# A change to a kernel

A Trainium2 kernel in Tile for eight cores. Each change is traced through the code before it is run; then its result is given, and at the end why.

## The inputs

From the reference program:

~~~python
D_MODEL = 1024
BATCH = 1
SEQ = 1024
DEPTH = 1
CTX_LEN = 256
GRID_W = 64
D_CONV = 1024
CONV_W = 3
N_HEADS = 8
DK = 64
DV = 128
D_MLSTM = N_HEADS * DV
D_FF = 4 * D_MODEL
CHUNK = 128
N_DIR = 2
N_BRANCH = 2
EPS = 1e-6
STATE_SPLITS = (N_HEADS * DK, D_MLSTM, N_DIR * N_HEADS, N_DIR * N_HEADS)
REST_SPLITS = (N_HEADS * DK, D_MLSTM, D_CONV, D_CONV, D_CONV, N_BRANCH * D_MODEL)
COL_SPLITS = STATE_SPLITS + REST_SPLITS
D_IN = sum(COL_SPLITS)
N_STATE_COLS = sum(STATE_SPLITS)
COL_OFFSETS = tuple(np.cumsum(COL_SPLITS)[:-1].tolist())
STATE_OFFSETS = tuple(np.cumsum(STATE_SPLITS)[:-1].tolist())
F_GATE_OFFSET = N_HEADS * DK + D_MLSTM + N_DIR * N_HEADS
kernel_name = "hybrid_conv_mlstm_prefix_dit"
_drawn_inputs = setup_float32
def setup_float32(seed: int = 0) -> dict:
    key = jax.random.key(0)
    ks = jax.random.split(key, 20)
    def nrm(k, shape, s):
        return jax.random.normal(k, shape, jnp.float32) * s
    b_in = nrm(ks[7], (DEPTH, D_IN), 0.02)
    b_in = b_in.at[:, F_GATE_OFFSET:F_GATE_OFFSET + N_DIR * N_HEADS].add(
        jnp.tile(jnp.linspace(3.0, 6.0, N_HEADS), N_DIR))
    return {
        "x": nrm(ks[0], (BATCH, SEQ, D_MODEL), 1.0),
        "c": nrm(ks[1], (BATCH, D_MODEL), 1.0),
        "ctx": nrm(ks[2], (BATCH, CTX_LEN, D_MODEL), 1.0),
        "c_ctx": nrm(ks[3], (D_MODEL,), 1.0),
        "w_mod": nrm(ks[4], (DEPTH, D_MODEL, 6 * D_MODEL), 0.5 * D_MODEL ** -0.5),
        "b_mod": nrm(ks[5], (DEPTH, 6 * D_MODEL), 0.02),
        "norm1_w": 1.0 + nrm(ks[6], (DEPTH, D_MODEL), 0.02),
        "w_in": nrm(ks[8], (DEPTH, D_MODEL, D_IN), D_MODEL ** -0.5),
        "b_in": b_in,
        "conv_w": nrm(ks[9], (DEPTH, CONV_W, D_CONV), 0.5),
        "mlstm_norm_w": 1.0 + nrm(ks[10], (DEPTH, D_MLSTM), 0.02),
        "w_conv_out": nrm(ks[11], (DEPTH, D_CONV, D_MODEL), D_CONV ** -0.5),
        "w_mlstm_out": nrm(ks[12], (DEPTH, D_MLSTM, D_MODEL), D_MLSTM ** -0.5),
        "w_out": nrm(ks[13], (DEPTH, D_MODEL, D_MODEL), D_MODEL ** -0.5),
        "norm2_w": 1.0 + nrm(ks[14], (DEPTH, D_MODEL), 0.02),
        "w_ff1": nrm(ks[15], (DEPTH, D_MODEL, D_FF), D_MODEL ** -0.5),
        "w_ff2": nrm(ks[16], (DEPTH, D_FF, D_MODEL), D_FF ** -0.5),
        "final_norm_w": 1.0 + nrm(ks[17], (D_MODEL,), 0.02),
    }
def setup_float32(seed=0):
    import zlib
    import numpy as np
    out = dict(_drawn_inputs(seed))
    spreads = {}
    factors = {'ctx': 24.792,
     'c_ctx': 27.344,
     'norm1_w': 6.798,
     'mlstm_norm_w': 64.0,
     'norm2_w': 48.784,
     'final_norm_w': 8.045,
     'w_mlstm_out': 3.082}
    for name, (base, spread) in spreads.items():
        noise = np.random.default_rng([zlib.crc32(name.encode()), seed]).standard_normal(out[name].shape)
        drawn = base * np.exp(spread * noise) if base else spread * noise
        out[name] = __import__('jax').numpy.asarray(drawn.astype(out[name].dtype))
    for name, factor in factors.items():
        out[name] = (out[name] * factor).astype(out[name].dtype)
    return out
def setup_inputs():
    return {k: jnp.asarray(v).astype(jnp.bfloat16) for k, v in setup_float32(0).items()}
~~~

## The kernel

This version passes the check below. Parts that the changes do not touch are left out, as marked.

~~~python
from contextlib import ExitStack
from concourse import bass, mybir
from concourse.libnrt import PhysicalAddress, get_dma_mask_from_physical, logical_to_physical_core_id
from concourse.kernels.custom_comms.mesh import tile_mesh_allgather_device, tile_mesh_alltoall_device
F32 = mybir.dt.float32
BF16 = mybir.dt.bfloat16
ACT = mybir.ActivationFunctionType
ALU = mybir.AluOpType
P = 128
T = 1024
D = 1024
KD = 8
EPS = 1e-6
BIG = -1.0e30
GROUPS = [list(range(8))]
# ... lines 16 to 24 left out
def kernel(tc, ins, outs):
# ... lines 26 to 30 left out
    pid = nc.partition_id()
    with ExitStack() as es:
# ... lines 33 to 37 left out
        cst = pool("cst")
        big = pool("big")
        wp = pool("wp", 5)
        rot = pool("rot", 2)
        sm = pool("sm", 2)
        dram = es.enter_context(tc.tile_pool(name="dram", bufs=1, space=bass.MemoryType.DRAM))
        ps_mm = es.enter_context(tc.psum_pool(name="ps_mm", bufs=4))
        ps_tr = es.enter_context(tc.psum_pool(name="ps_tr", bufs=2))
        ps_sm = es.enter_context(tc.psum_pool(name="ps_sm", bufs=2))
# ... lines 47 to 50 left out
        def smt(shape, dt=F32, name="sm"):
            return ps_sm.tile(shape, dt, name=name, tag="sm")
        cv = cst.tile([16, P], BF16, name="cv")
        wmod1 = big.tile([P, KD, 2, P], BF16, name="wmod1", tag="wmod1")
        wm_v = w_mod.rearrange("(k p) (s d) -> p k s d", p=P, d=D)
        for s in range(2):
            nc.sync.dma_start(out=wmod1[:, :, s, :], in_=wm_v[:, :, s, bass.ds(pid * P, P)])
        nc.scalar.dma_start(out=cv[0:8, :], in_=c.rearrange("o (k p) -> (o k) p", p=P))
        nc.scalar.dma_start(out=cv[8:16, :], in_=c_ctx.rearrange("(k p) -> k p", p=P))
        bi_v = b_in[:, 2080:8224].rearrange("o (s d) -> o s d", d=D)
# ... lines 61 to 63 left out
        nc.scalar.dma_start(out=br[:, 64:128], in_=b_in[:, bass.ds(pid * 64, 64)])
        nc.scalar.dma_start(out=br[:, 128:256], in_=b_in[:, bass.ds(pid * P + 512, P)])
        nc.scalar.dma_start(out=bg[:], in_=b_in[:, 1536:1568])
        nc.scalar.dma_start(out=br[:, 0:64], in_=b_in[:, bass.ds(pid * 64 + 1568, 64)])
        nc.scalar.dma_start(out=br[:, 260:388], in_=b_in[:, bass.ds(pid * P + 2080, P)])
        xst = big.tile([P, 10, D], BF16, name="xst", tag="xst")
# ... lines 70 to 72 left out
        wr0 = big.tile([P, KD, 388], BF16, name="wr0", tag="wr0")
        wg = big.tile([P, KD, 32], BF16, name="wg")
        wmrg = big.tile([P, KD, 2, P], BF16, name="wmrg", tag="wmrg")
        wcv = big.tile([P, KD, 3, P], BF16, name="wcv", tag="wcv")
        wi_v = w_in.rearrange("(k p) n -> p k n", p=P)
        w6 = w_in[:, 2080:8224].rearrange("(k p) (s d) -> p k s d", p=P, d=D)
        load_x(0)
        load_x(1)
        nc.sync.dma_start(out=wr0[:, :, 64:128], in_=wi_v[:, :, bass.ds(pid * 64, 64)])
# ... lines 82 to 89 stand in the diff
                 for hf in range(2) for kq in range(4)]
        wts = []
        slots = [wp.tile([P, KD, 512], BF16, name=f"ws{i}", tag=f"ws{i}", bufs=1)[:] for i in range(5)]
        def stream(n=1):
            for _ in range(n):
                if len(wts) < len(srcs):
                    t = slots[len(wts) % NSLOT]
                    nc.sync.dma_start(out=t, in_=srcs[len(wts)])
                    wts.append(t)
        identf = cst.tile([P, P], F32, name="identf")
        nc.gpsimd.memset(identf[:], 0.0)
        nc.gpsimd.affine_select(out=identf[:], in_=identf[:], compare_op=ALU.not_equal, fill=1.0, base=0,
                                pattern=[[-1, P]], channel_multiplier=1)
        identb = cst.tile([P, P], BF16, name="identb")
        nc.gpsimd.tensor_copy(out=identb[:], in_=identf[:])
        onesb = cst.tile([1, P], BF16, name="onesb")
        nc.gpsimd.memset(onesb[:], 1.0)
# ... lines 107 to 109 left out
        bm_v = b_mod.rearrange("o (s d) -> o s d", d=D)
        nc.gpsimd.dma_start(out=bm_row[:], in_=bm_v[:, 0:2, bass.ds(pid * P, P)])
        vec = cst.tile([23, P], BF16, name="vec")
        nc.gpsimd.dma_start(out=vec[0:8, :], in_=ins["norm1_w"][:, :].rearrange("o (k p) -> (o k) p", p=P))
        nc.gpsimd.dma_start(out=vec[8:16, :], in_=ins["norm2_w"][:, :].rearrange("o (k p) -> (o k) p", p=P))
        nc.gpsimd.dma_start(out=vec[16:19, :], in_=ins["conv_w"][0])
        nc.gpsimd.dma_start(out=vec[19:20, :], in_=ins["mlstm_norm_w"][:, :])
        nc.gpsimd.dma_start(out=vec[20:23, :], in_=bi_v[0, 1:4, bass.ds(pid * P, P)])
        def rsqrt(dst, ss, n, scale):
            t = sm.tile([P, n], F32, name="rs_t", tag="rs_t")
            nc.gpsimd.tensor_scalar(out=t[:], in0=ss, scalar1=scale, scalar2=EPS, op0=ALU.mult, op1=ALU.add)
            nc.gpsimd.tensor_tensor(out=dst, in0=t[:], in1=halfneg[:, 0:n], op=ALU.pow)
        ps_v = trt([P, 16], BF16, name="ps_v")
        nc.tensor.transpose(ps_v[:], cv[:], identb[0:16, 0:16])
# ... lines 124 to 128 left out
        nc.vector.tensor_scalar(out=hv[:], in0=ct[:], scalar1=0.5, scalar2=None, op0=ALU.mult)
        st = cst.tile([P, 2, KD], BF16, name="st")
# ... lines 131 to 136 left out
        m1_last = nc.tensor.matmul(ps_m1[:], lhsT=onesb[:, 0:2], rhs=bm_row[:].rearrange("o s d -> o (s d)"), start=False, stop=True)
# ... lines 138 to 140 left out
        tile_mesh_allgather_device(tc, m1r[:], m1s[:], "R a f -> S (R a) f", replica_groups=GROUPS)
        nc.gpsimd.dma_start(out=bmg[:], in_=bi_v[:, 4:6, bass.ds(pid * P, P)])
        bm2_row = cst.tile([1, 4, P], BF16, name="bm2_row")
        nc.gpsimd.dma_start(out=bm2_row[:], in_=bm_v[:, 2:6, bass.ds(pid * P, P)])
        gate_dma = nc.sync.dma_start(out=wg[:], in_=wi_v[:, :, 1536:1568])
        tc.add_manual_dep(gate_dma.ins, m1_last.ins.name, mybir.DependencyInfo(mybir.DependencyClass.Sync, mybir.DependencyReason.DATA))
        nc.sync.dma_start(out=wr0[:, :, 0:64], in_=wi_v[:, :, bass.ds(pid * 64 + 1568, 64)])
        load_x(2)
        load_x(3)
        nc.sync.dma_start(out=wr0[:, :, 260:388], in_=w6[:, :, 0, bass.ds(pid * P, P)])
        for i in range(4, 10):
            load_x(i)
        for s in range(3):
            nc.sync.dma_start(out=wcv[:, :, s, :], in_=w6[:, :, 1 + s, bass.ds(pid * P, P)])
        for s in range(2):
            nc.sync.dma_start(out=wmrg[:, :, s, :], in_=w6[:, :, 4 + s, bass.ds(pid * P, P)])
        wmod2 = big.tile([P, KD, 4, P], BF16, name="wmod2", tag="wmod2")
        for s in range(4):
            nc.sync.dma_start(out=wmod2[:, :, s, :], in_=wm_v[:, :, 2 + s, bass.ds(pid * P, P)])
        xo = big.tile([P, D], BF16, name="xo")
        nc.sync.dma_start(out=xo[:], in_=x[bass.ds(pid * P, P), :])
        fw = cst.tile([P, D], BF16, name="fw")
        nc.sync.dma_start(out=fw[:], in_=ins["final_norm_w"][:].rearrange("(o d) -> o d", o=1).to_broadcast([P, D]))
        stream(5)
        zsb = big.tile([P, 4096], BF16, name="zsb", tag="zsb")[:, 0:3840].rearrange("p (i b c) -> p i b c", i=10, b=2)
        qT = big.tile([P, 8, P], BF16, name="qT", tag="m2")
# ... lines 167 to 169 left out
                                pattern=[[1, P]], channel_multiplier=1)
        onesf = cst.tile([64, P], F32, name="onesf")
        nc.gpsimd.memset(onesf[:], 1.0)
        hsel = cst.tile([1, 2, P], F32, name="hsel")
        nc.gpsimd.memset(hsel[:], 0.0)
# ... lines 175 to 188 stand in the diff
        MR = cst.tile([1, 2, 2, 32], F32, name="MR")
        nc.gpsimd.memset(MR[:], 0.0)
# ... lines 191 to 199 stand in the diff
        def sumsq(i):
            junk = rot.tile([P, D], BF16, name="junk", tag="junk", bufs=1)
            nc.scalar.activation(junk[:], xst[:, i, :], ACT.Square, accum_out=ss[:, i:i + 1])
        def tok_T(i):
            tp = trt([P, KD, P], BF16, name="tp")
            for k in range(KD):
                nc.tensor.transpose(tp[:, k], xst[:, i, k * P:(k + 1) * P], identb[:])
            if i % 3 == 2:
                nc.scalar.copy(out=xT[:, :, i * P:(i + 1) * P], in_=tp[:])
            else:
                nc.vector.tensor_copy(out=xT[:, :, i * P:(i + 1) * P], in_=tp[:])
        for i in range(2):
            tok_T(i)
# ... lines 213 to 218 stand in the diff
        nc.vector.tensor_copy(out=vt[:], in_=ps_w[:])
        nc.vector.tensor_copy(out=wr0[:, :, 256:260],
                              in_=wg[:].rearrange("p k (g h) -> p k g h", h=8)[:, :, :, bass.ds(pid, 1)].rearrange("p k g h -> p k (g h)"))
        nc.vector.tensor_copy(out=br[:, 256:260],
                              in_=bg[:].rearrange("p (g h) -> p g h", h=8)[:, :, bass.ds(pid, 1)].rearrange("p g h -> p (g h)"))
        nc.vector.tensor_scalar(out=wr0[:, :, 64:128], in0=wr0[:, :, 64:128], scalar1=0.125, scalar2=None, op0=ALU.mult)
        nc.vector.tensor_scalar(out=br[:, 64:128], in0=br[:, 64:128], scalar1=0.125, scalar2=None, op0=ALU.mult)
        ps_mt = smt([P, 2, 16], name="ps_mt")
        for s in range(2):
            nc.tensor.matmul(ps_mt[:, s], lhsT=m1r[:, s * P:(s + 1) * P], rhs=identf[0:16, 0:16], start=True, stop=True)
# ... lines 229 to 231 left out
        for a in range(2):
            nc.vector.scalar_tensor_tensor(out=scl[:, a], in0=modc[:, 1, :, a], scalar=1.0, in1=vt[:, 0:8],
                                           op0=ALU.add, op1=ALU.mult)
# ... lines 235 to 239 left out
        for a, dst, go, lo in ((1, wc, 192, 64), (0, wx, 256, 0)):
            gf = sm.tile([P, KD, 4], F32, name="gf", tag="gf")
            nc.vector.tensor_mul(out=gf[:], in0=wr0[:, :, 256:260], in1=scl[:, a, :].unsqueeze(2).to_broadcast([P, KD, 4]))
            nc.vector.tensor_copy(out=dst[:, :, go:go + 4], in_=gf[:])
            nc.vector.tensor_sub(out=dst[:, :, go + 4:go + 8], in0=gf[:], in1=dst[:, :, go:go + 4])
            for k in range(KD):
                nc.vector.tensor_scalar(out=dst[:, k, 0:256 - lo], in0=wr0[:, k, lo:256], scalar1=scl[:, a, k:k + 1], scalar2=None, op0=ALU.mult)
        cb = []
        for a, lo, hi in ((1, 64, 260), (0, 0, 388)):
            pc = mmt([P, 388], name="pcb")
            for k in range(KD):
                nc.tensor.matmul(pc[:, lo:hi], lhsT=shb[:, 0, k, a:a + 1].to_broadcast([P, P]), rhs=wr0[:, k, lo:hi], start=(k == 0), stop=False)
            for k in range(KD):
                nc.tensor.matmul(pc[:, 256:260], lhsT=shb[:, 1, k, a:a + 1].to_broadcast([P, P]), rhs=wr0[:, k, 256:260], start=False, stop=False)
            nc.tensor.matmul(pc[:, lo:hi], lhsT=onesb[:], rhs=br[:, lo:hi], start=False, stop=True)
            t = cst.tile([P, hi - lo], F32, name=f"cb{a}")
            nc.scalar.copy(out=t[:], in_=pc[:, lo:hi])
            cb.insert(0, t)
        cbx, cbc = cb
        for k in range(KD):
            nc.vector.tensor_scalar(out=wx[:, k, 264:392], in0=wr0[:, k, 260:388], scalar1=scl[:, 0, k:k + 1], scalar2=None, op0=ALU.mult)
        graw = cst.tile([P, 10, 8], F32, name="graw")
        to1 = big.tile([P, 8, P], BF16, name="to1")
        def proj_in(i):
            psA = mmt([P, 392], name="psA")
            r = rstd[:, i:i + 1]
            if i < 2:
                for k in range(KD):
                    nc.tensor.matmul(psA[:, 64:264], lhsT=xT[:, k, i * P:(i + 1) * P], rhs=wc[:, k, :], start=(k == 0), stop=(k == 7))
                nc.vector.scalar_tensor_tensor(out=zsb[:, i, 0, 64:128], in0=psA[:, 64:128], scalar=r, in1=cbc[:, 0:64], op0=ALU.mult, op1=ALU.add)
                nc.vector.scalar_tensor_tensor(out=zsb[:, i, 1, 0:128], in0=psA[:, 128:256], scalar=r, in1=cbc[:, 64:192], op0=ALU.mult, op1=ALU.add)
                nc.vector.tensor_copy(out=graw[:, i, :], in_=psA[:, 256:264])
                return
            for k in range(KD):
                nc.tensor.matmul(psA[:], lhsT=xT[:, k, i * P:(i + 1) * P], rhs=wx[:, k, :], start=(k == 0), stop=(k == 7))
            nc.vector.tensor_copy(out=graw[:, i, :], in_=psA[:, 256:264])
            nc.vector.scalar_tensor_tensor(out=zsb[:, i, :, 0:128], in0=psA[:, 0:256].rearrange("p (b c) -> p b c", b=2), scalar=r,
                                           in1=cbx[:, 0:256].rearrange("p (b c) -> p b c", b=2), op0=ALU.mult, op1=ALU.add)
            tt = sm.tile([P, P], F32, name="tt", tag="tt")
            nc.vector.scalar_tensor_tensor(out=tt[:], in0=psA[:, 264:392], scalar=r, in1=cbx[:, 260:388], op0=ALU.mult, op1=ALU.add)
# ... lines 280 to 283 left out
        def qk_T(g):
            tq = trt([P, 2, 4, P], BF16, name="tq")
            for n in range(4):
                nc.tensor.transpose(tq[:, 0, n], zsb[:, 2 + 4 * g + n, 0, 0:128], identb[:])
            for n in range(4):
                nc.tensor.transpose(tq[:, 1, n], zsb[:, 2 + 4 * g + n, 0, 64:192], identb[:])
            nc.vector.tensor_copy(out=qT[0:64, 4 * g:4 * g + 4, :], in_=tq[0:64, 0])
            nc.scalar.copy(out=kqT[:, 4 * g:4 * g + 4, :], in_=tq[:, 1])
        for i in range(4, 7):
# ... lines 293 to 304 stand in the diff
        proj_in(4)
        tok_T(6)
        proj_in(5)
        tok_T(7)
        q_copy(0)
# ... lines 310 to 314 left out
        slots += [wl1[:, 0, :, 0:512], wl1[:, 1, :, 0:512]]
        stream(2)
        proj_in(8)
        qk_T(0)
        pcc = smt([P, 3], name="pcc")
        for s in range(3):
            for k in range(KD):
                nc.tensor.matmul(pcc[:, s:s + 1], lhsT=wcv[:, k, s, :], rhs=shb[:, 0, k, 0:1], start=(k == 0), stop=(k == 7))
        cc3 = cst.tile([P, 3], F32, name="cc3")
        nc.vector.tensor_add(out=cc3[:], in0=pcc[:], in1=vt[:, 20:23])
        for k in range(KD):
            nc.vector.tensor_scalar(out=wcv[:, k], in0=wcv[:, k], scalar1=scl[:, 0, k:k + 1], scalar2=None, op0=ALU.mult)
        snd_ag = big.tile([P, 8, 3, P], BF16, name="snd_ag")
        rcv_ag = big.tile([P, 8, 3, P], BF16, name="rcv_ag")
        rB = big.tile([P, 2, 512], F32, name="rB", tag="rB")
        conv_ps = {}
        def rstd_rows(hh):
            pr = mmt([P, 4, P], name="pr")
            for n in range(4):
                for v in range(2):
                    nc.tensor.matmul(pr[:, n], lhsT=rh[:, v, hh * 4 + n:hh * 4 + n + 1].to_broadcast([P, P]), rhs=identb[:],
                                     start=(v == 0), stop=(v == 1))
            nc.scalar.copy(out=rB[:, hh], in_=pr[:].rearrange("p n t -> p (n t)"))
        def conv_mm(hh, s):
            pc = mmt([P, 512], name="pc")
            for k in range(KD):
                nc.tensor.matmul(pc[:], lhsT=wcv[:, k, s, :], rhs=xT[:, k, 256 + hh * 512:256 + hh * 512 + 512], start=(k == 0), stop=(k == 7))
            t = rot.tile([P, 512], BF16, name="ct", tag=f"ct{s}")
            nc.vector.tensor_mul(out=t[:], in0=pc[:], in1=rB[:, hh])
            conv_ps[hh, s] = t
        def conv_fin(hh):
            gcs = rot.tile([P, 512], BF16, name="gcs", tag="gcs", bufs=1)
            nc.scalar.activation(gcs[:], conv_ps[hh, 1][:], ACT.Identity, bias=cc3[:, 1:2])
            u = rot.tile([P, 8, 64], BF16, name="u", tag="u", bufs=1)
            nc.vector.scalar_tensor_tensor(out=u[:].rearrange("p r w -> p (r w)"), in0=conv_ps[hh, 0][:], scalar=cc3[:, 0:1], in1=gcs[:],
                                           op0=ALU.add, op1=ALU.mult)
            a2 = rot.tile([P, 8, 64], F32, name="a2", tag="junk", bufs=1)
            nc.scalar.activation(a2[:], u[:], ACT.Copy, scale=vt[:, 17:18])
            nc.vector.scalar_tensor_tensor(out=a2[:, :, 1:64], in0=u[:, :, 0:63], scalar=vt[:, 16:17], in1=a2[:, :, 1:64], op0=ALU.mult, op1=ALU.add)
            nc.vector.scalar_tensor_tensor(out=a2[:, :, 0:63], in0=u[:, :, 1:64], scalar=vt[:, 18:19], in1=a2[:, :, 0:63], op0=ALU.mult, op1=ALU.add)
            gbs = rot.tile([P, 512], BF16, name="gbs", tag="gbs", bufs=1)
            nc.scalar.activation(gbs[:], conv_ps[hh, 2][:], ACT.Identity, bias=cc3[:, 2:3])
            nc.gpsimd.tensor_mul(out=snd_ag[:, hh * 4:(hh + 1) * 4, 0, :], in0=gbs[:].rearrange("p (s t) -> p s t", t=P),
                                 in1=a2[:].rearrange("p (s r) w -> p s (r w)", s=4))
        def merge_const():
            pm = mmt([P, 256], name="pm")
            for k in range(KD):
                nc.tensor.matmul(pm[:], lhsT=shb[:, 0, k, 0:1].to_broadcast([P, P]), rhs=wmrg[:, k].rearrange("p s d -> p (s d)"), start=(k == 0), stop=False)
            nc.tensor.matmul(pm[:], lhsT=onesb[:], rhs=bmg[:].rearrange("o s d -> o (s d)"), start=False, stop=True)
            t = cst.tile([P, 256], F32, name="cbm")
            nc.scalar.copy(out=t[:], in_=pm[:])
            for k in range(KD):
                nc.vector.tensor_scalar(out=wmrg[:, k], in0=wmrg[:, k], scalar1=scl[:, 0, k:k + 1], scalar2=None, op0=ALU.mult)
            return t
        def merge_mm(cc):
            pg = mmt([P, 256], name="pg")
            for k in range(KD):
                nc.tensor.matmul(pg[:], lhsT=xT[:, k, (cc + 2) * P:(cc + 3) * P], rhs=wmrg[:, k].rearrange("p s d -> p (s d)"),
                                 start=(k == 0), stop=(k == 7))
# ... lines 374 to 385 stand in the diff
        for lo, hi, cbt, off in ((0, 2, cbc, 192), (2, 10, cbx, 256)):
            nc.vector.tensor_add(out=G[:].rearrange("p g d i -> p (g d) i")[:, :, lo:hi], in0=gs[:].rearrange("p i g -> p g i")[:, :, lo:hi],
                                 in1=cbt[:, off:off + 4].unsqueeze(2).to_broadcast([P, 4, hi - lo]))
        nc.scalar.preload_act_table_set("natural_log_exp_and_others")
        fg = G[:, 1].rearrange("p d j -> p (d j)")
        af = cst.tile([P, 64], F32, name="af")
        nc.scalar.activation(af[:], fg, ACT.Abs)
        ef = cst.tile([P, 64], F32, name="ef")
        nc.scalar.activation(ef[:], af[:], ACT.Exp, scale=-1.0)
        lf1 = cst.tile([P, 64], F32, name="lf1")
# ... lines 396 to 411 stand in the diff
        nc.vector.tensor_copy(out=rows[32:64], in_=pgv[32:64, :, 1])
        abm = cst.tile([64, 3, P], F32, name="abm")
        cm = cst.tile([64, P], F32, name="cm")
# ... lines 415 to 429 stand in the diff
        nc.tensor.matmul(ps_c[:, 1], lhsT=abm[:, 1, 127:128], rhs=identf[0:64, 0:64], start=True, stop=True)
        crow = cst.tile([1, 2, 2, 10], F32, name="crow")
        pcr = ps_c[:].rearrange("o s (d j) -> o s d j", d=2)
        nc.vector.tensor_copy(out=crow[:, :, 0, :], in_=pcr[:, :, 0, 0:10])
        nc.vector.tensor_copy(out=crow[:, :, 1, 0:2], in_=pcr[:, :, 1, 0:2][:, :, ::-1])
        nc.vector.tensor_copy(out=crow[:, :, 1, 2:10], in_=pcr[:, :, 1, 2:10][:, :, ::-1])
        for d in range(2):
            nc.vector.tensor_tensor_scan(out=MP[:, 0, d, 1:11], data0=crow[:, 0, d], data1=crow[:, 1, d],
                                         initial=0.0, op0=ALU.max, op1=ALU.add)
# ... lines 439 to 444 left out
        conv_mm(0, 2)
        ps_b = smt([P, 139], name="ps_b")
# ... lines 447 to 455 left out
        nc.scalar.copy(out=mb[:], in_=ps_b[:, 0:138])
        mbv = mb[:, 0:128].rearrange("p (s d j) -> p s d j", s=2, d=2)
        conv_mm(1, 0)
        ps_k = smt([P, 3, 64], name="ps_k")
        for q in range(3):
            nc.tensor.matmul(ps_k[:, q], lhsT=abt[:, q], rhs=identf[0:64, 0:64], start=True, stop=True)
        cols = cst.tile([P, 3, 2, 32], F32, name="cols")
        nc.scalar.copy(out=cols[:].rearrange("p q d j -> p q (d j)"), in_=ps_k[:])
# ... lines 464 to 467 left out
        nc.vector.scalar_tensor_tensor(out=Ev[:, 2], in0=cols[:, 1, :, 0:10], scalar=-1.0, in1=cols[:, 2, :, 0:10], op0=ALU.mult, op1=ALU.subtract)
        nc.vector.tensor_scalar(out=Ev[:, 2], in0=Ev[:, 2], scalar1=88.0, scalar2=None, op0=ALU.min)
        nc.vector.tensor_copy(out=E[:, 60:70], in_=mb[:, 128:138])
        EX = cst.tile([P, 70], F32, name="EX")
        nc.scalar.activation(EX[:], E[:], ACT.Exp)
        EXv = EX[:, 0:60].rearrange("p (q d j) -> p q d j", q=3, d=2)
        Mr = cst.tile([64, 2, P], F32, name="Mr")
# ... lines 475 to 500 stand in the diff
                    nc.scalar.activation(Dt[:, cc, d], ps_d[:, n, d], ACT.Exp, bias=cols[:, 0, d, cc + 2:cc + 3])
        def smat(g):
            ps_s = smt([P, 4, P], name="ps_s")
            for n in range(4):
                nc.tensor.matmul(ps_s[:, n], lhsT=kqT[:, 4 * g + n, :], rhs=qT[:, 4 * g + n, :], start=True, stop=True)
            return ps_s
        def dpair(cp, ps_s):
# ... lines 508 to 514 stand in the diff
                nc.tensor.matmul(ps_u[:, q], lhsT=kw[:, i0 + q].rearrange("p d k -> p (d k)"), rhs=zsb[:, i0 + q, 1, 0:129], start=True, stop=True)
            nc.scalar.copy(out=U[0:64, i0:i0 + n, :], in_=ps_u[0:64, 0:n])
            p1 = 0 if i0 == 0 else 12 - i0 - n
            nc.scalar.copy(out=U[64:128, p1:p1 + n, :][:, ::-1, :], in_=ps_u[64:128, 0:n])
        def states(lo, hi):
            for j in range(lo, hi):
                nc.vector.scalar_tensor_tensor(out=U[:, j], in0=U[:, j - 1], scalar=EX[:, 60 + j:61 + j], in1=U[:, j], op0=ALU.mult, op1=ALU.add)
# ... lines 522 to 561 stand in the diff
        hss = cst.tile([P, 8], F32, name="hss")
        hr = cst.tile([P, 8], F32, name="hr")
        y = big.tile([P, 8, P], BF16, name="y", tag="qs")
        def hout(cc):
            i = cc + 2
            ps_n = mmt([P, 2, 129], name="ps_n")
            nc.tensor.matmul(ps_n[:].rearrange("p d v -> p (d v)"), lhsT=qsT[:, cc], rhs=Cb[:, cc].rearrange("p d v -> p (d v)"),
                             start=True, stop=False)
            for d in range(2):
                nc.tensor.matmul(ps_n[:, d], lhsT=Dt[:, cc, d], rhs=zsb[:, i, 1, 0:129], start=False, stop=(d == 1))
            dn = sm.tile([P, 2], F32, name="dn", tag="dn")
            nc.vector.scalar_tensor_tensor(out=dn[:], in0=ps_n[:, :, 128], scalar=-1.0, in1=EXv[:, 2, :, i], op0=ALU.mult, op1=ALU.max)
# ... lines 574 to 576 left out
        def hout2(cc, ps_n, dn):
            hf = sm.tile([P, P], F32, name="hf", tag="hf")
            nc.scalar.mul(out=hf[:], in_=ps_n[:, 0, 0:128], mul=dn[:, 0:1])
            nc.vector.scalar_tensor_tensor(out=hA[:, cc], in0=ps_n[:, 1, 0:128], scalar=dn[:, 1:2], in1=hf[:], op0=ALU.mult, op1=ALU.add)
            hj = sm.tile([P, P], BF16, name="hj", tag="hj")
            nc.scalar.activation(hj[:], hA[:, cc], ACT.Square, accum_out=hss[:, cc:cc + 1])
        def hfin(g):
            sl = slice(4 * g, 4 * g + 4)
            ty = trt([P, 4, P], BF16, name="ty")
            for n in range(4):
                cc = 4 * g + n
                nc.vector.scalar_tensor_tensor(out=y[:, cc], in0=hA[:, cc], scalar=hr[:, cc:cc + 1], in1=to1[:, cc, :], op0=ALU.mult, op1=ALU.mult)
                nc.tensor.transpose(ty[:, n], y[:, cc], identb[:])
            nc.scalar.mul(out=snd_b[:, sl, :], in_=ty[:], mul=wnh[:])
        held = None
        for cc in range(8):
# ... lines 593 to 598 stand in the diff
        hout2(*held)
        rsqrt(hr[:, 4:8], hss[:, 4:8], 4, 1.0 / P)
# ... lines 601 to 606 stand in the diff
            pss = []
            for half in range(2):
                ps = mmt([P, 512], name=name)
                for k in range(KD):
                    nc.tensor.matmul(ps[:], lhsT=lhsT_of(k), rhs=wts[w0 + half][:, k, :], start=(k == 0), stop=(k == 7))
                pss.append(ps)
                stream()
                if after:
                    after(half, ps)
            return pss
        m = big.tile([P, D], BF16, name="m", tag="m2")
# ... lines 618 to 633 stand in the diff
                nc.tensor.transpose(tm[:, k], m[:, (hf * 4 + k) * P:(hf * 4 + k + 1) * P], identb[:])
            nc.scalar.activation(mT[:, hf * 4:hf * 4 + 4], tm[:], ACT.Copy, scale=0.5)
        x1 = big.tile([P, D], F32, name="x1", tag="wmod1")
        s4 = cst.tile([P, 4], F32, name="s4")
        def res1(hf, ps):
            sl = slice(hf * 512, hf * 512 + 512)
            nc.vector.tensor_mul(out=x1[:, sl], in0=ps[:], in1=g1[:].rearrange("p k d -> p (k d)")[:, sl])
            nc.vector.tensor_add(out=x1[:, sl], in0=x1[:, sl], in1=xo[:, sl])
            junk = rot.tile([P, D], BF16, name="junk", tag="junk", bufs=1)
            nc.scalar.activation(junk[:, 0:512], x1[:, sl], ACT.Square, accum_out=s4[:, hf:hf + 1])
        def row_rstd(c0, name):
# ... lines 645 to 647 left out
            rsqrt(r[:], sq[:], 1, 1.0 / D)
            return r
        proj(lambda k: mT[:, k, :], 4, "psO", res1)
        r2 = row_rstd(0, "r2")
        ps_2 = smt([P, 16], name="ps_2")
        nc.tensor.matmul(ps_2[:], lhsT=m2r[:], rhs=identf[0:16, 0:16], start=True, stop=True)
# ... lines 654 to 656 left out
        nc.vector.scalar_tensor_tensor(out=s2[:], in0=mod2[:, 8:16], scalar=1.0, in1=vt[:, 8:16], op0=ALU.add, op1=ALU.mult)
        xn2 = big.tile([P, D], BF16, name="xn2", tag="m2")
        nc.scalar.mul(out=xn2[:, 0:512], in_=x1[:, 0:512], mul=r2[:])
        nc.vector.tensor_scalar(out=xn2[:, 512:1024], in0=x1[:, 512:1024], scalar1=r2[:], scalar2=None, op0=ALU.mult)
        h2T = big.tile([P, KD, P], BF16, name="h2T", tag="T2")
        for hf in range(2):
            th2 = trt([P, 4, P], BF16, name="th2")
            for k in range(4):
                nc.tensor.transpose(th2[:, k], xn2[:, (hf * 4 + k) * P:(hf * 4 + k + 1) * P], identb[:])
            for k in range(4):
                kk = hf * 4 + k
                if k != 1:
                    nc.vector.tensor_scalar(out=h2T[:, kk], in0=th2[:, k], scalar1=s2[:, kk:kk + 1], scalar2=mod2[:, kk:kk + 1], op0=ALU.mult, op1=ALU.add)
                else:
                    nc.scalar.activation(h2T[:, kk], th2[:, k], ACT.Identity, scale=s2[:, kk:kk + 1], bias=mod2[:, kk:kk + 1])
        uT = big.tile([P, 32, P], BF16, name="uT", tag="wmod2")
        for nb in range(8):
# ... lines 674 to 677 left out
            stream()
# ... lines 679 to 681 left out
            nc.vector.scalar_tensor_tensor(out=uT[:, nb * 4:nb * 4 + 4, :].rearrange("p f t -> p (f t)"), in0=pff, scalar=0.0, in1=rl[:],
                                           op0=ALU.max, op1=ALU.mult)
        x2 = big.tile([P, D], F32, name="x2", tag="wmrg")
        fin = big.tile([P, D], BF16, name="fin", tag="m2")
        xw = big.tile([P, 1024], F32, name="xw", tag="rB")[:, 0:512]
        for hf in range(2):
            sl = slice(hf * 512, hf * 512 + 512)
            pz = mmt([P, 512], name="pz")
            for kq in range(4):
                for k in range(KD):
                    nc.tensor.matmul(pz[:], lhsT=uT[:, kq * 8 + k, :], rhs=wts[14 + hf * 4 + kq][:, k, :], start=(kq == 0 and k == 0),
                                     stop=(kq == 3 and k == 7))
                stream()
            nc.vector.tensor_mul(out=x2[:, sl], in0=pz[:], in1=g2.rearrange("p k d -> p (k d)")[:, sl])
            nc.vector.tensor_add(out=x2[:, sl], in0=x2[:, sl], in1=x1[:, sl])
            junk = rot.tile([P, D], BF16, name="junk", tag="junk", bufs=1)
            nc.scalar.activation(junk[:, 0:512], x2[:, sl], ACT.Square, accum_out=s4[:, 2 + hf:3 + hf])
            if hf == 0:
                nc.vector.tensor_mul(out=xw, in0=x2[:, sl], in1=fw[:, sl])
        r3 = row_rstd(2, "r3")
        nc.scalar.mul(out=fin[:, 0:512], in_=xw, mul=r3[:])
# ... lines 703 to 710 stand in the diff
                rank = arm.logical % 8
                if rank:
                    src = int(arm) % 128
# ... lines 714 to 723 stand in the diff
~~~

## The check

Each version is built for the chip and then run in the instruction-level simulator with its race detector on. The run must end, and the outputs must be finite and agree with the reference within bounds. A version can fail by a data race, a semaphore race, a deadlock, NaN or inf, wrong values, a read of memory that it has not written, or a refusal by the build. The simulator fills memory that was never written with NaN and refuses most reads of bytes that still belong to an earlier tile. Tile gives a tile its slot at its first write; tiles of one tag take their slots in the order in which the code first writes them, while other ready work may be reordered; a deadlock over slots is found when the kernel is built.

## Change 1, to the kernel above

~~~diff
--- before.py
+++ after.py
@@ -82,8 +82,8 @@
         nc.sync.dma_start(out=wr0[:, :, 128:256], in_=wi_v[:, :, bass.ds(pid * P + 512, P)])
         def kview(w, half):
             return w.rearrange("(k p) n -> p k n", p=P)[:, :, half * 512:(half + 1) * 512]
-        srcs = [kview(ins["w_conv_out"][0], hf) for hf in range(2)]
-        srcs += [kview(ins["w_mlstm_out"][0], hf) for hf in range(2)]
+        srcs = [kview(ins["w_mlstm_out"][0], hf) for hf in range(2)]
+        srcs += [kview(ins["w_conv_out"][0], hf) for hf in range(2)]
         srcs += [kview(ins["w_out"][0], hf) for hf in range(2)]
         srcs += [ins["w_ff1"][0].rearrange("(k p) n -> p k n", p=P)[:, :, nb * 512:(nb + 1) * 512] for nb in range(8)]
         srcs += [ins["w_ff2"][0][kq * 1024:(kq + 1) * 1024, hf * 512:(hf + 1) * 512].rearrange("(k p) n -> p k n", p=P)
@@ -175,14 +175,15 @@
         nc.gpsimd.memset(hsel[:, 0, 0:64], 1.0)
         nc.gpsimd.memset(hsel[:, 1, 64:128], 1.0)
         negib = cst.tile([P, 64], BF16, name="negib")
-        nc.gpsimd.tensor_scalar(out=negib[:], in0=identf[:, 0:64], scalar1=-1.0, scalar2=None, op0=ALU.mult)
+        nc.gpsimd.tensor_add(out=negib[:], in0=identf[:, 0:64], in1=identf[:, 64:128])
+        nc.gpsimd.tensor_scalar(out=negib[:], in0=negib[:], scalar1=-1.0, scalar2=None, op0=ALU.mult)
         mask = cst.tile([P, 2, P], BF16, name="mask")
         nc.gpsimd.memset(mask[:], 0.0)
         nc.gpsimd.affine_select(out=mask[:, 0], in_=mask[:, 0], compare_op=ALU.is_ge, fill=BIG, base=0,
                                 pattern=[[1, P]], channel_multiplier=-1)
         nc.gpsimd.affine_select(out=mask[:, 1], in_=mask[:, 1], compare_op=ALU.is_ge, fill=BIG, base=0,
                                 pattern=[[-1, P]], channel_multiplier=1)
-        Mb = cst.tile([P, 3, P], BF16, name="Mb")
+        Mb = cst.tile([P, 2, P], BF16, name="Mb")
         nc.gpsimd.memset(Mb[:], 0.0)
         G = cst.tile([P, 2, 2, 32], F32, name="G")
         nc.gpsimd.memset(G[:], 0.0)
@@ -191,9 +192,7 @@
         MP = cst.tile([1, 2, 2, 12], F32, name="MP")
         nc.gpsimd.memset(MP[:], 0.0)
         Cb = big.tile([P, 8, 2, 129], BF16, name="Cb")
-        nc.gpsimd.memset(Cb[:], 0.0)
         nc.gpsimd.memset(zsb[:, :, 1, 128:129], 1.0)
-        nc.gpsimd.memset(qT[64:128], 0.0)
         xT = big.tile([P, KD, 1280], BF16, name="xT", tag="xT")
         ss = cst.tile([P, 10], F32, name="ss")
         rstd = cst.tile([P, 10], F32, name="rstd")
@@ -213,6 +212,8 @@
         for i in range(4):
             sumsq(i)
         rsqrt(rstd[:, 0:4], ss[:, 0:4], 4, 1.0 / D)
+        nc.gpsimd.memset(qT[64:128], 0.0)
+        nc.gpsimd.memset(Cb[:], 0.0)
         ps_w = trt([P, 23], BF16, name="ps_w")
         nc.tensor.transpose(ps_w[:], vec[:], identb[0:23, 0:23])
         vt = cst.tile([P, 23], F32, name="vt")
@@ -293,12 +294,12 @@
             sumsq(i)
         proj_in(0)
         tok_T(2)
+        for i in range(7, 10):
+            sumsq(i)
+        rsqrt(rstd[:, 4:10], ss[:, 4:10], 6, 1.0 / D)
         proj_in(1)
         tok_T(3)
         proj_in(2)
-        for i in range(7, 10):
-            sumsq(i)
-        rsqrt(rstd[:, 4:10], ss[:, 4:10], 6, 1.0 / D)
         tok_T(4)
         proj_in(3)
         tok_T(5)
@@ -374,12 +375,14 @@
             t = sm.tile([P, 256], F32, name="mg", tag="mg")
             nc.vector.scalar_tensor_tensor(out=t[:], in0=pg[:], scalar=rstd[:, cc + 2:cc + 3], in1=cbm[:], op0=ALU.mult, op1=ALU.add)
             nc.scalar.activation(snd_ag[:, cc, 1:3].rearrange("p s d -> p (s d)"), t[:], ACT.Tanh, scale=0.5)
+        rh = cst.tile([P, 2, 8], BF16, name="rh")
+        nc.vector.tensor_copy(out=rh[:, 0], in_=rstd[:, 2:10])
+        nc.vector.tensor_sub(out=rh[:, 1], in0=rstd[:, 2:10], in1=rh[:, 0])
+        rstd_rows(0)
+        rstd_rows(1)
         cbm = merge_const()
         proj_in(9)
         q_copy(1)
-        rh = cst.tile([P, 2, 8], BF16, name="rh")
-        nc.vector.tensor_copy(out=rh[:, 0], in_=rstd[:, 2:10])
-        nc.vector.tensor_sub(out=rh[:, 1], in0=rstd[:, 2:10], in1=rh[:, 0])
         gs = cst.tile([P, 10, 4], F32, name="gs")
         nc.vector.tensor_add(out=gs[:], in0=graw[:, :, 0:4], in1=graw[:, :, 4:8])
         nc.vector.tensor_mul(out=gs[:], in0=gs[:], in1=rstd[:].unsqueeze(2).to_broadcast([P, 10, 4]))
@@ -396,16 +399,14 @@
         nc.scalar.activation(lf1[:], ef[:], ACT.Ln, bias=1.0)
         lf = cst.tile([P, 64], F32, name="lf")
         nc.vector.scalar_tensor_tensor(out=lf[:], in0=fg, scalar=0.0, in1=lf1[:], op0=ALU.min, op1=ALU.subtract)
-        rstd_rows(0)
-        rstd_rows(1)
         conv_mm(0, 0)
-        qk_T(1)
         ig = G[:, 0].rearrange("p d j -> p (d j)")
         ps_g = smt([64, 4, P], name="ps_g")
         nc.tensor.matmul(ps_g[:, 0], lhsT=ig, rhs=identf[:], start=True, stop=True)
         nc.tensor.matmul(ps_g[:, 1], lhsT=ig, rhs=antif[:], start=True, stop=True)
         nc.tensor.matmul(ps_g[:, 2], lhsT=lf[:], rhs=identf[:], start=True, stop=True)
         nc.tensor.matmul(ps_g[:, 3], lhsT=lf[:], rhs=antif[:], start=True, stop=True)
+        qk_T(1)
         rows = cst.tile([64, 2, P], F32, name="rows")
         pgv = ps_g[:].rearrange("p (q f) t -> p q f t", f=2)
         nc.vector.tensor_copy(out=rows[0:32], in_=pgv[0:32, :, 0])
@@ -415,15 +416,6 @@
         nc.vector.tensor_tensor_scan(out=abm[:, 1], data0=onesf[:], data1=rows[:, 1], initial=0.0, op0=ALU.mult, op1=ALU.add)
         nc.vector.tensor_sub(out=abm[:, 0], in0=rows[:, 0], in1=abm[:, 1])
         nc.vector.tensor_tensor_scan(out=cm[:], data0=abm[:, 0], data1=abm[:, 0], initial=BIG, op0=ALU.max, op1=ALU.max)
-        ps_m2 = smt([1, 512], name="ps_m2")
-        for k in range(KD):
-            nc.tensor.matmul(ps_m2[:], lhsT=st[:, 0, k:k + 1], rhs=wmod2[:, k].rearrange("p s d -> p (s d)"),
-                             start=(k == 0), stop=False)
-        nc.tensor.matmul(ps_m2[:], lhsT=onesb[:, 0:1], rhs=bm2_row[:].rearrange("o s d -> o (s d)"), start=False, stop=True)
-        m2s = cst.tile([1, 512], F32, name="m2s")
-        nc.vector.tensor_copy(out=m2s[:], in_=ps_m2[:])
-        m2d = dram.tile([8, 4, P], F32, name="m2d")
-        tile_mesh_allgather_device(tc, m2d[:].rearrange("r s p -> r (s p)"), m2s[:], "R a f -> S (R a) f", replica_groups=GROUPS)
         conv_mm(0, 1)
         ps_c = smt([1, 2, 64], name="ps_c")
         nc.tensor.matmul(ps_c[:, 0], lhsT=cm[:, 127:128], rhs=identf[0:64, 0:64], start=True, stop=True)
@@ -475,26 +467,24 @@
         nc.gpsimd.tensor_copy(out=Mb[0:64, 0], in_=abt[:, 2])
         nc.gpsimd.tensor_sub(out=Mr[:, 0], in0=abt[:, 2], in1=Mb[0:64, 0])
         nc.gpsimd.tensor_copy(out=Mb[0:64, 1], in_=Mr[:, 0])
-        nc.gpsimd.tensor_sub(out=Mb[0:64, 2], in0=Mr[:, 0], in1=Mb[0:64, 1])
+        nc.gpsimd.tensor_copy(out=Mb[64:128, 0], in_=Mb[0:64, 1])
+        nc.gpsimd.tensor_sub(out=Mb[0:64, 1], in0=Mr[:, 0], in1=Mb[0:64, 1])
         kw = big.tile([P, 1600], BF16, name="kw", tag="wc")[:, 0:1280].rearrange("p (i d k) -> p i d k", i=10, d=2)
         nc.vector.tensor_mul(out=kw, in0=zsb[:, :, 0, 64:128].unsqueeze(2).to_broadcast([P, 10, 2, 64]),
                              in1=EXv[:, 0].rearrange("p d j -> p j d").unsqueeze(3).to_broadcast([P, 10, 2, 64]))
         qs = big.tile([P, 8, 2, 64], BF16, name="qs", tag="qs")
         nc.gpsimd.tensor_mul(out=qs[:], in0=zsb[:, 2:10, 0, 0:64].unsqueeze(2).to_broadcast([P, 8, 2, 64]),
                              in1=EXv[:, 1, :, 2:10].rearrange("p d j -> p j d").unsqueeze(3).to_broadcast([P, 8, 2, 64]))
-        conv_mm(1, 1)
-        conv_fin(0)
-        conv_mm(1, 2)
         Dt = big.tile([P, 8, 2, P], BF16, name="Dt", tag="wmod1")
         def dmat(cp):
             ps_d = mmt([P, 2, 2, P], name="ps_d")
             for n in range(2):
                 cc = cp * 2 + n
+                nc.tensor.matmul(ps_d[:, n].rearrange("p d t -> p (d t)"), lhsT=identb[:], rhs=mask[:].rearrange("p d t -> p (d t)"), start=True, stop=False)
                 for d in range(2):
-                    nc.tensor.matmul(ps_d[:, n, d], lhsT=identb[:], rhs=mask[:, d, :], start=True, stop=False)
                     r = d * 32 + cc + 2
-                    for v in range(3):
-                        nc.tensor.matmul(ps_d[:, n, d], lhsT=negib[:, r:r + 1].to_broadcast([P, P]), rhs=Mb[:, v, :], start=False, stop=(v == 2))
+                    for v in range(2):
+                        nc.tensor.matmul(ps_d[:, n, d], lhsT=negib[:, r:r + 1].to_broadcast([P, P]), rhs=Mb[:, v, :], start=False, stop=(d == 1 and v == 1))
             for n in range(2):
                 cc = cp * 2 + n
                 for d in range(2):
@@ -508,7 +498,8 @@
             dmat(cp)
             nc.vector.tensor_mul(out=Dt[:, 2 * cp:2 * cp + 2], in0=Dt[:, 2 * cp:2 * cp + 2],
                                  in1=ps_s[:, 2 * (cp % 2):2 * (cp % 2) + 2].unsqueeze(2).to_broadcast([P, 2, 2, P]))
-        U = big.tile([P, 1536], F32, name="U", tag="wcv")[:, 0:1290].rearrange("p (j v) -> p j v", v=129)
+        conv_mm(1, 1)
+        U = big.tile([P, 1552], F32, name="U", tag="wr0")[:, 0:1290].rearrange("p (j v) -> p j v", v=129)
         for i0, n in ((0, 2), (2, 3), (5, 3), (8, 2)):
             ps_u = smt([P, 3, 129], name="ps_u")
             for q in range(n):
@@ -522,40 +513,24 @@
         wnh = cst.tile([P, 1], F32, name="wnh")
         nc.gpsimd.tensor_scalar(out=wnh[:], in0=vt[:, 19:20], scalar1=0.5, scalar2=None, op0=ALU.mult)
         nc.gpsimd.tensor_scalar(out=to1[:], in0=to1[:], scalar1=1.0, scalar2=None, op0=ALU.add)
+        conv_mm(1, 2)
+        states(1, 9)
+        nc.gpsimd.tensor_copy(out=Cb[0:64, :, 0, :], in_=U[0:64, 1:9, :])
         ps_s0 = smat(0)
+        ps_s1 = smat(1)
+        dpair(0, ps_s0)
+        nc.scalar.copy(out=Cb[64:128, :, 1, :], in_=U[64:128, 1:9, :][:, ::-1, :])
         merge_mm(0)
-        dpair(0, ps_s0)
-        states(1, 3)
-        merge_mm(1)
         dpair(1, ps_s0)
-        states(3, 5)
-        merge_mm(2)
-        ps_s1 = smat(1)
-        dpair(2, ps_s1)
-        states(5, 7)
-        merge_mm(3)
-        dpair(3, ps_s1)
-        states(7, 9)
-        nc.gpsimd.tensor_copy(out=Cb[0:64, :, 0, :], in_=U[0:64, 1:9, :])
-        nc.scalar.copy(out=Cb[64:128, :, 1, :], in_=U[64:128, 1:9, :][:, ::-1, :])
         tqs = trt([P, 8, P], BF16, name="tqs")
         for cc in range(8):
             nc.tensor.transpose(tqs[:, cc], qs[:, cc].rearrange("p d k -> p (d k)"), identb[:])
         qsT = big.tile([P, 8, P], BF16, name="qsT")
         nc.vector.tensor_copy(out=qsT[:], in_=tqs[:])
-        merge_mm(4)
-        conv_fin(1)
-        for cc in range(5, 8):
-            merge_mm(cc)
-        tile_mesh_alltoall_device(tc, rcv_ag[:].rearrange("p r s d -> p r (s d)"), snd_ag[:].rearrange("p r s d -> p r (s d)"), replica_groups=GROUPS)
-        g1 = big.tile([P, KD, P], F32, name="g1", tag="wmrg")
-        nc.sync.dma_start(out=g1[:], in_=m2d[:, 0, :].unsqueeze(0).to_broadcast([P, KD, P]))
-        m2r = cst.tile([16, P], F32, name="m2r")
-        nc.sync.dma_start(out=m2r[0:8, :], in_=m2d[:, 1, :])
-        nc.sync.dma_start(out=m2r[8:16, :], in_=m2d[:, 2, :])
-        wl2 = big.tile([P, 2, KD, 640], BF16, name="wl2", tag="xT")
-        slots += [wl2[:, 0, :, 0:512], wl2[:, 1, :, 0:512]]
-        stream(2)
+        merge_mm(1)
+        dpair(2, ps_s1)
+        merge_mm(2)
+        dpair(3, ps_s1)
         snd_b = big.tile([P, 8, P], BF16, name="snd_b")
         rcv_b = big.tile([P, 8, P], BF16, name="rcv_b")
         hA = big.tile([P, 8, P], F32, name="hA", tag="rB")
@@ -593,6 +568,8 @@
             got = (cc,) + hout(cc)
             if held:
                 hout2(*held)
+            if cc in (1, 3, 5):
+                merge_mm(3 + cc // 2)
             if cc == 4:
                 rsqrt(hr[:, 0:4], hss[:, 0:4], 4, 1.0 / P)
             held = got
@@ -601,6 +578,28 @@
         hfin(0)
         hfin(1)
         tile_mesh_alltoall_device(tc, rcv_b[:], snd_b[:], replica_groups=GROUPS)
+        merge_mm(6)
+        conv_fin(0)
+        merge_mm(7)
+        conv_fin(1)
+        tile_mesh_alltoall_device(tc, rcv_ag[:].rearrange("p r s d -> p r (s d)"), snd_ag[:].rearrange("p r s d -> p r (s d)"), replica_groups=GROUPS)
+        wl2 = big.tile([P, 2, KD, 640], BF16, name="wl2", tag="xT")
+        slots += [wl2[:, 0, :, 0:512], wl2[:, 1, :, 0:512]]
+        stream(2)
+        ps_m2 = smt([1, 512], name="ps_m2")
+        for k in range(KD):
+            nc.tensor.matmul(ps_m2[:], lhsT=st[:, 0, k:k + 1], rhs=wmod2[:, k].rearrange("p s d -> p (s d)"),
+                             start=(k == 0), stop=False)
+        nc.tensor.matmul(ps_m2[:], lhsT=onesb[:, 0:1], rhs=bm2_row[:].rearrange("o s d -> o (s d)"), start=False, stop=True)
+        m2s = cst.tile([1, 512], F32, name="m2s")
+        nc.vector.tensor_copy(out=m2s[:], in_=ps_m2[:])
+        m2d = dram.tile([8, 4, P], F32, name="m2d")
+        tile_mesh_allgather_device(tc, m2d[:].rearrange("r s p -> r (s p)"), m2s[:], "R a f -> S (R a) f", replica_groups=GROUPS)
+        g1 = big.tile([P, KD, P], F32, name="g1", tag="wmrg")
+        nc.sync.dma_start(out=g1[:], in_=m2d[:, 0, :].unsqueeze(0).to_broadcast([P, KD, P]))
+        m2r = cst.tile([16, P], F32, name="m2r")
+        nc.sync.dma_start(out=m2r[0:8, :], in_=m2d[:, 1, :])
+        nc.sync.dma_start(out=m2r[8:16, :], in_=m2d[:, 2, :])
         g2 = big.tile([P, 2 * KD, P], F32, name="g2", tag="zsb")[:, 0:KD]
         nc.sync.dma_start(out=g2, in_=m2d[:, 3, :].unsqueeze(0).to_broadcast([P, KD, P]))
         def proj(lhsT_of, w0, name, after=None):
@@ -618,16 +617,16 @@
         ma = big.tile([P, 12, P], F32, name="ma", tag="wcv")[:, 0:8]
         mbt = big.tile([P, 1552], F32, name="mbt", tag="wr0")[:, 0:1024].rearrange("p (r d) -> p r d", d=P)
         mT = big.tile([P, KD, P], BF16, name="mT", tag="T2")
+        def gate_b(hf, ps):
+            nc.vector.scalar_tensor_tensor(out=mbt[:, hf * 4:hf * 4 + 4, :], in0=rcv_ag[:, hf * 4:hf * 4 + 4, 2, :], scalar=1.0,
+                                           in1=ps[:].rearrange("p (r d) -> p r d", d=P), op0=ALU.add, op1=ALU.mult)
         def gate_a(hf, ps):
             nc.vector.scalar_tensor_tensor(out=ma[:, hf * 4:hf * 4 + 4, :], in0=rcv_ag[:, hf * 4:hf * 4 + 4, 1, :], scalar=1.0,
                                            in1=ps[:].rearrange("p (r d) -> p r d", d=P), op0=ALU.add, op1=ALU.mult)
-        def gate_b(hf, ps):
-            nc.vector.scalar_tensor_tensor(out=mbt[:, hf * 4:hf * 4 + 4, :], in0=rcv_ag[:, hf * 4:hf * 4 + 4, 2, :], scalar=1.0,
-                                           in1=ps[:].rearrange("p (r d) -> p r d", d=P), op0=ALU.add, op1=ALU.mult)
             nc.vector.tensor_add(out=m[:, hf * 512:(hf + 1) * 512], in0=ma[:, hf * 4:hf * 4 + 4, :].rearrange("p r d -> p (r d)"),
                                  in1=mbt[:, hf * 4:hf * 4 + 4, :].rearrange("p r d -> p (r d)"))
-        proj(lambda k: rcv_ag[:, k, 0, :], 0, "psY", gate_a)
-        proj(lambda k: rcv_b[:, k, :], 2, "psY", gate_b)
+        proj(lambda k: rcv_b[:, k, :], 0, "psY", gate_b)
+        proj(lambda k: rcv_ag[:, k, 0, :], 2, "psY", gate_a)
         for hf in range(2):
             tm = trt([P, 4, P], BF16, name="tm")
             for k in range(4):
@@ -703,8 +702,7 @@
         nc.vector.scalar_tensor_tensor(out=fin[:, 512:1024], in0=x2[:, 512:1024], scalar=r3[:], in1=fw[:, 512:1024], op0=ALU.mult, op1=ALU.mult)
         every = big.tile([P, 10, D], BF16, name="every", tag="xT")[:, 0:8]
         out_v = out[0].rearrange("(r p) d -> p r d", p=P)
-        with tc.collective(replica_groups=GROUPS, shared_outs=[every], sems=1) as cc:
-            (recv,) = cc.sems
+        with tc.collective(replica_groups=GROUPS, shared_outs=[every], sems=2) as cc:
             phys = [logical_to_physical_core_id(lg, 0, trn_type="TRN2") for lg in range(8)]
             n_in = sum(bin(get_dma_mask_from_physical(p, phys[0])).count("1") for p in phys[1:])
             for arm in tc.SwitchCoreId([ET.Pool], n=512):
@@ -714,10 +712,13 @@
                     dst = logical_to_physical_core_id(arm.logical - rank, arm.node_id_4, trn_type="TRN2")
                     pa = PhysicalAddress.from_phys(dst, node_id=arm.node_id_4)
                     mask = get_dma_mask_from_physical(src, dst)
-                    cc.remote_dma(every[:, rank, :], fin[:], remote_sem=recv, pid=pa.pnc, routing_id=pa.rid, dma_engine_mask=mask)
+                    for n in range(2):
+                        cc.remote_dma(every[n * 64:n * 64 + 64, rank, :], fin[n * 64:n * 64 + 64, :], remote_sem=cc.sems[n], pid=pa.pnc, routing_id=pa.rid, dma_engine_mask=mask)
                 else:
                     cc.wait_entry_barrier(synchronizes=[every])
-                    cc.wait_inc(recv, n_in, acquire=[every])
+                    for n in range(2):
+                        cc.wait_inc(cc.sems[n], n_in, acquire=[every[n * 64:n * 64 + 64]])
         with tc.If(pid == 0):
-            nc.sync.dma_start(out=out_v[:, 1:8], in_=every[:, 1:8])
             nc.scalar.dma_start(out=out_v[:, 0], in_=fin[:])
+            for n in range(2):
+                nc.sync.dma_start(out=out_v[n * 64:n * 64 + 64, 1:8], in_=every[n * 64:n * 64 + 64, 1:8])
~~~

### Trace

1. Hunks in order.
 - `srcs`: mlstm weights become indices 0-1, conv weights 2-3.
 - `negib` becomes a sum of two identity halves, negated in place; `Mb` goes from 3 planes to 2; the memsets of `Cb` and `qT[64:128]` move after the first `rsqrt`.
 - `sumsq(7..9)` and the second `rsqrt` move before `proj_in(1)`.
 - `rh` and `rstd_rows` move before `merge_const`; `qk_T(1)` goes after the `ps_g` matmuls; the `ps_m2` block and its allgather move late.
 - `Mb` gets a copy to partitions 64-127; `dmat` uses one 256-column start and two planes.
 - `U` moves from tag `wcv` to `wr0`; `states`, `smat`, `merge_mm`, `conv_mm` and `conv_fin` are reordered; the `rcv_ag` exchange follows the `rcv_b` exchange.
 - `gate_a`/`gate_b` and the `proj` calls swap.
 - The last collective uses two semaphores and two 64-partition halves.

2. Weights. `proj(lambda k: rcv_b[:, k, :], 0, ...)` uses wts 0-1, now mlstm, and `proj(lambda k: rcv_ag[:, k, 0, :], 2, ...)` uses 2-3, now conv. `gate_b` writes `mbt` for both halves in the first proj. `gate_a` then writes `ma` and adds `mbt` into `m`. Every read follows its write.

3. Slots of the stream. `stream(5)` fills 0-4 and wl1's `stream(2)` gives 5-6. The moved `stream(2)` for wl2 still precedes every `proj`, so it gives 7-8. The NSLOT line is left out, but the index sequence is unchanged.

4. Does the two-plane mask arithmetic hold? `negib` at partition p is -1 in column p mod 64. Take cc=0, d=0: r=2, so the broadcast lhsT has -1 at partitions 2 and 66. Plane 0 holds hi at 2 and mid at 66: `tensor_copy(out=Mb[64:128, 0], in_=Mb[0:64, 1])` runs before plane 1 is overwritten. Plane 1 holds `Mr - mid` at 2 and, at 66, the zero of `memset(Mb[:], 0.0)`. The sum is -(hi+mid+lo), the old three terms. For cc=7, d=1: r=41, partitions 41 and 105, both within range.

5. Is the Pool copy from partitions 0-63 to 64-127 safe? PSUM is not involved, both sides start on quadrant boundaries and the dtypes match. The GPSIMD page of the Trainium skill warns that consecutive Pool instructions do not form a barrier between cores, so program order alone does not suffice: the copy reads what the preceding Pool copy wrote in `Mb[0:64, 1]`, and `tensor_sub` then overwrites those bytes. Both pairs name overlapping bytes of one tile, so Tile's access history records a RAW and a WAR edge and places the semaphores. What remains is whether such an edge is waited on within one engine; Tile's account claims all semaphores, so no fault is shown. This stays the riskiest new access.

6. `dmat` accumulation. `ps_d` is 2x2x128 fp32 = 2048 B, one bank. For n=0, start clears the bank's bits and writes columns 0-255; the four vector-plane matmuls add, d=0 in 0-127 and d=1 in 128-255. For n=1, start clears the bits of the whole bank, n=0 included, but n=0 gets no further matmul and its data stay. Columns 256-511 then accumulate. The stop only at d=1 matches `ps_n` in `hout`, and `last_mm` has no effect according to the skill's PSUM page. The Exp reads come after all ten matmuls.

7. Moved memsets. `qT[64:128]` is zeroed before `qk_T(0)` fills 0-63 and before `smat` reads all 128. `Cb` is zeroed before the two copies that write `Cb[0:64, :, 0]` and `Cb[64:128, :, 1]`, so the unwritten quadrants read as 0 in `hout`. Neither reader precedes its memset.

8. `rstd`. Rows 0-3 come from the first `rsqrt`. Rows 4-9 need ss 4-9; `sumsq(4..6)` precedes `proj_in(0)` and 7-9 now follow it. `rh` reads `rstd[:, 2:10]` after that. `proj_in(4)` and later read written columns. `rB` is written by `rstd_rows` before the first `conv_mm`, and `hA` takes its tag after `conv_mm(1, 2)`.

9. `U` in tag `wr0`: 1552 x 4 = 6208 B, and wr0 is 8 x 388 x 2 = 6208 B, so there is no growth. wr0's last printed readers are the `wx` scalings, before `U`'s first write. The next holder, `mbt`, is first written after both `Cb` copies. `ma` follows wcv directly, after `conv_mm(1, 2)`.
 `states(1, 9)` reads all ten columns: p1 is 0, 7, 4, 2 for the four groups, covering 0-9 in the upper half.

10. PSUM slots, is there a cycle? `sm` has two: after four `ps_u` tiles, `ps_s0` and `ps_s1` hold both until `dpair(3)`, and no other `sm` tile is written in between. `ps_m2` comes after. `mm` has four: in `hout`, `ps_n` for cc and cc-1 are held while `pg` takes a third, so one is left. `ps_g` is held across `qk_T(1)`, which uses `tr`.

11. `merge_mm` coverage: 0, 1, 2 in the attention part; cc=1, 3, 5 give 3, 4, 5; then 6 and 7. `conv_fin(0)` and `(1)` precede the `rcv_ag` exchange. The `ct0..2` tags have two buffers for two hh each, so holding all six to the end fits.

12. Late tag users. `g1` takes wmrg after `merge_mm(7)`; wl2 takes xT likewise. `uT` takes wmod2 after the `ps_m2` matmuls. `g2` takes zsb after the last `hout`. `m2d` is written by the allgather before its DMA reads, with the dependency tracked. All cores issue the collectives in one order; `conv_fin`'s Pool multiply may queue behind the first exchange, which does not need it, so no loop forms.

13. The last collective. Each sender issues two remote DMAs to different semaphores; each wait expects `n_in`, the popcount over seven sources. Per semaphore there is one DMA per source with the same mask, so the count is unchanged if each engine in the mask posts one. Any k up to 16 that divides 128 also divides 64. No increment of half 0 can satisfy half 1's wait. `acquire` covers partitions 0-63 and 64-127 separately, and the output DMAs read the same halves, with ranks 1-7 only. Is rank 0 unwritten and read? `out_v[:, 0]` comes from `fin`. The entry barrier still names the whole of `every`.

14. Weighing: no printed line gives a fault. The riskiest new access is the Pool partition-shifting copy of `Mb`, closed by the overlapping named bytes from which Tile derives its waits; next are the partial `acquire` slices, matched by the halves of the output DMAs. The version is expected to pass, with a data race around `Mb` as the leading alternative.

Verdict before the run: it passes the check (chance of passing: 80 in 100).

### Result

The version passed the check.

## Why change 1 passed

A near version deadlocked:

~~~text
concourse.bass_interp.DeadlockException: Deadlock detected!
Tile wl2_1275 (needed by I-1276, InstDMACopy from kernel.py::97) is waiting for a slot of tag 'xT' of pool 'big' (bufs=1); all of that tag's slots are held by xT_273.
Tile U_877 (needed by I-881, InstTensorCopy from kernel.py::507) is waiting for a slot of tag 'wcv' of pool 'big' (bufs=1); all of that tag's slots are held by wcv_147.
Tile ps_u_889 (needed by I-890, InstMatmult from kernel.py::506) is waiting for a slot of tag 'sm' of pool 'ps_sm' (bufs=2); all of that tag's slots are held by ps_u_878, ps_u_883.
If the tiles on a line above must be live at the same time, raise bufs= for their tag or give some of them another tag.
[cut]
~~~

From that version to this one:

~~~diff
--- before.py
+++ after.py
@@ -485,5 +485,5 @@
                     r = d * 32 + cc + 2
                     for v in range(2):
-                        nc.tensor.matmul(ps_d[:, n, d], lhsT=negib[:, r:r + 1].to_broadcast([P, P]), rhs=Mb[:, v, :], start=False, stop=(v == 1))
+                        nc.tensor.matmul(ps_d[:, n, d], lhsT=negib[:, r:r + 1].to_broadcast([P, P]), rhs=Mb[:, v, :], start=False, stop=(d == 1 and v == 1))
             for n in range(2):
                 cc = cp * 2 + n
@@ -500,5 +500,5 @@
                                  in1=ps_s[:, 2 * (cp % 2):2 * (cp % 2) + 2].unsqueeze(2).to_broadcast([P, 2, 2, P]))
         conv_mm(1, 1)
-        U = big.tile([P, 1536], F32, name="U", tag="wcv")[:, 0:1290].rearrange("p (j v) -> p j v", v=129)
+        U = big.tile([P, 1552], F32, name="U", tag="wr0")[:, 0:1290].rearrange("p (j v) -> p j v", v=129)
         for i0, n in ((0, 2), (2, 3), (5, 3), (8, 2)):
             ps_u = smt([P, 3, 129], name="ps_u")
~~~

The place most easily broken is the slot of `U`. Its first write, `nc.scalar.copy(out=U[0:64, i0:i0 + n, :], ...)`, stands in the code before `conv_mm(1, 2)`, which still reads `wcv[:, k, s, :]`. The passing line is `tag="wr0"`: the printed readers of `wr0` end with the scalings into `wx`, long before, so that slot frees. The next holder, `mbt`, is written after both `Cb` copies from `U`.

The near version has `tag="wcv"`. Its message says that U_877 waits while wcv_147 holds the only slot, and that a third `ps_u` waits while ps_u_878 and ps_u_883 hold both `sm` slots. Those two tiles empty only through copies into `U`. The last wcv reader comes after the `ps_u` matmuls in code, likely stuck behind the ps_u matmul named; the message is cut and does not name it. wl2_1275 waiting on xT_273 is likely downstream, since later matmuls read `xT`.

The rule comes from the message and the stated build behaviour: a tile takes a slot at its first write, once the old holder's readers are done. The other differing line, `stop=(d == 1 and v == 1)`, changes no slot and likely plays no part in this deadlock.

On a chip. No chip run of this version is shown, and a pass in the simulator leaves that open.

The trace in hindsight. The forecast was right. Step 9 decided it: it names wr0's last readers and `mbt`. It does not say that a wcv reader stood after `U`'s write, and step 14 ranked `Mb` riskiest instead. Its "`states(1, 9)` reads all ten columns" is false: j runs from 1 to 8, so columns 0-8 are read, and the `Cb` copies take 1-8; column 9 is written but not read.

Step 5: "program order alone does not suffice". Counted from each operand's start, both 64-partition instructions run on cores 0-3, so each core reads its own writes. Different cores meet on partitions 64-127: `memset(Mb[:], 0.0)` against the shifted copy.

Step 10: "hold both until dpair(3)". `ps_s0` is last read in `dpair(1)`. "`ps_n` for cc and cc-1 are held while pg takes a third": `hout2(*held)` precedes `merge_mm`, so cc-1 is already read in code order.

Step 13 guessed "if each engine in the mask posts one"; step 3 rested on the left-out NSLOT line. The result settles both for the simulator.

To carry over. When a new tile reuses a one-slot tag, check that every reader of the old holder precedes the new tile's first write in the code, especially where a matmul whose pool slot is freed only by that write stands in front of a remaining reader.
